# A change to a kernel

A Trainium2 kernel in raw Bass. Each change is traced through the code before it is run; then its result is given, and at the end why.

## The inputs

From the reference program:

~~~python
D_MODEL = 2048
BATCH = 1
SEQ = 512
DEPTH = 1
CHUNK = 64
N_MIXERS = 2
EPS = 1e-6
SSM_EXPAND = 2
D_INNER = SSM_EXPAND * D_MODEL
SSM_HEADDIM = 64
SSM_HEADS = D_INNER // SSM_HEADDIM
SSM_GROUPS = 8
SSM_HEADS_PER_GROUP = SSM_HEADS // SSM_GROUPS
SSM_STATE = 128
SSM_CONV = 4
SSD_CHUNK = CHUNK
CONV_DIM = D_INNER + 2 * SSM_GROUPS * SSM_STATE
SSM_IN = D_INNER + CONV_DIM + SSM_HEADS
DT_MIN = 1e-3
DT_MAX = 1e-1
POOL_EXPAND = 2
D_POOL = POOL_EXPAND * D_MODEL
POOL_WINDOWS = (2, 4, 8, 16)
POOL_GROUPS = len(POOL_WINDOWS)
POOL_GROUP_DIM = D_POOL // POOL_GROUPS
D_MIX = D_MODEL
D_RNN = D_MIX // 2
RNN_BLOCKS = 16
RNN_BLOCK = D_RNN // RNN_BLOCKS
CONV_WIDTH = 4
LRU_C = 8.0
MLA_HEADS = 8
QK_NOPE = 128
QK_ROPE = 64
V_HEAD = 128
D_ATT = MLA_HEADS * V_HEAD
Q_LORA = 512
KV_LORA = 512
ROPE_THETA = 10000.0
Q_BLOCK = 128
IN_SPLITS = (D_RNN, D_RNN, Q_LORA, KV_LORA, QK_ROPE, D_ATT)
D_IN = D_RNN + D_RNN + Q_LORA + KV_LORA + QK_ROPE + D_ATT
ADA_SCALE = 0.5
def setup_inputs(seed=0):
    out = dict(first_inputs(seed))
    for name, value in second_inputs(seed + 1).items():
        if name != "x":
            out[name + "_2"] = value
    return out
def setup_inputs(seed=0):
    import zlib
    import numpy as np
    out = dict(_drawn_inputs(seed))
    spreads = {}
    factors = {'ssm_conv_b': 5.634,
     'b_ada_2': 5.668,
     'conv_b_2': 8.0,
     'b_rg_a_2': 200.0,
     'b_rg_x_2': 64.0,
     'q_a_norm_2': 8.0,
     'w_uq_2': 3.723,
     'kv_a_norm_2': 8.0,
     'q_norm_nope_2': 8.0,
     'q_norm_rope_2': 8.0,
     'k_norm_nope_2': 8.0,
     'k_norm_rope_2': 8.0,
     'w_rg_a_2': 2.772}
    for name, (base, spread) in spreads.items():
        noise = np.random.default_rng([zlib.crc32(name.encode()), seed]).standard_normal(out[name].shape)
        drawn = base * np.exp(spread * noise) if base else spread * noise
        out[name] = __import__('jax').numpy.asarray(drawn.astype(out[name].dtype))
    for name, factor in factors.items():
        out[name] = (out[name] * factor).astype(out[name].dtype)
    return out
~~~

## The kernel

This version passes the check below. Parts that the changes do not touch are left out, as marked.

~~~python
from contextlib import ExitStack
import numpy as np
import concourse.bass as bass
from concourse import mybir
F32 = mybir.dt.float32
F32R = mybir.dt.float32r
I32 = mybir.dt.int32
ALU = mybir.AluOpType
ACT = mybir.ActivationFunctionType
AX_X = mybir.AxisListType.X
P = 128
SEQ = 512
NT = SEQ // P
D = 2048
KB = D // P
EPS = 1e-6
D_INNER = 4096
GROUPS = 8
HPG = 8
HD = 64
HEADS = GROUPS * HPG
STATE = 128
TAPS = 4
CONV_DIM = D_INNER + 2 * GROUPS * STATE
CONV_BLOCKS = CONV_DIM // P
# ... lines 26 to 28 left out
RING = 4
UKT = 4
UCOL = 256
UNIT = UKT * UCOL
# ... lines 33 to 39 stand in the diff
ROW_LN, ROW_QA, ROW_KVA = 96, 112, 116
ROW_NORM = 224
ROW_CONV_B = 256
ROW_SHIFT_B, ROW_SCALE_B = 304, 320
ROW_CONV2_W, ROW_CONV2_B, ROW_LRU = 336, 368, 376
ROW_RG_A, ROW_RG_X, ROW_C = 384, 392, 400
# ... lines 46 to 56 left out
TKT, TCOL = 2, 512
OUT1_UPP = D_INNER // P // TKT
Y_HALF = D_INNER // P // 2
# ... lines 60 to 74 stand in the diff
    return L_OUT1 + (unit - U_OUT1) // RING + (unit > U_OUT1)
LRU_STEPS = 18
PAIR_STEPS = 21
# ... lines 78 to 83 stand in the diff
        self.eng, self.sem, self.n, self.base = eng, sem, 0, 0
    def done(self, instruction):
        instruction.then_inc(self.sem, 1)
        self.n += 1
    def wait(self, behind=0):
        self.eng.wait_ge(self.sem, self.base + (self.n - behind))
# ... lines 90 to 98 left out
def build_program(nc, x, ln_g, final_g, ssm_w_in, ssm_conv_w, ssm_conv_b, ssm_dt_bias, ssm_a_log, ssm_d,
# ... lines 100 to 103 left out
    with ctx:
        sem_names = {}
        def sem(name):
            assert name not in sem_names
            sem_names[name] = ctx.enter_context(nc.semaphore(name))
            return sem_names[name]
        def sb(name, shape, dt=F32, scope=ctx):
            return scope.enter_context(nc.sbuf_tensor(name, shape, dt))
        cs_rows = nc.dram_tensor("cs_rows", (HEADS, SEQ), F32).ap()
# ... lines 113 to 115 left out
        ps = ctx.enter_context(nc.psum_tensor("ps", [P, 8, 512], F32))
        w_raw = sb("w_raw", [P, RING, UNIT])
        w_hi = sb("w_hi", [P, RING, UNIT], F32R)
        w_lo = sb("w_lo", [P, RING, UNIT], F32R)
        ident = sb("ident", [P, P])
        ones = sb("ones", [P, P])
        cols = sb("cols", [P, 4 * P])
# ... lines 123 to 133 left out
        hn_hi = sb("hn_hi", [P, KB, SEQ], F32R, scope1)
        hn_lo = sb("hn_lo", [P, KB, SEQ], F32R, scope1)
        xraw = sb("xraw", [P, 6, 3 + SEQ], F32, scope1)
        tri = sb("tri", [P, P], F32, scope1)
        halves = sb("halves", [2, P], F32, scope1)
        d2 = sb("d_pairs", [2, HEADS // 2], F32, scope1)
        dcol = sb("dcol", [P, HEADS // 2], F32, scope1)
        convc = sb("convc", [P, TAPS + 1, CONV_BLOCKS], F32, scope1)
        prep = sb("prep", [P, 3 * NT, HEADS], F32, scope1)
        silu_c = sb("silu_c", [P, KB], F32, scope1)
        th_c = sb("th_c", [P, KB], F32, scope1)
        scope_x = ExitStack()
        xt = sb("xt", [P, NT, D], F32, scope_x)
        xjunk = sb("xjunk", [P, D], F32, scope_x)
        vrows = sb("vrows", [P, 4, P], F32, scope_x)
        xss = sb("xss", [P, NT], F32, scope_x)
        xrs = sb("xrs", [P, NT], F32, scope_x)
# ... lines 151 to 157 stand in the diff
        xst = sb("xst", [P, GB, SEQ], F32, scope_g)
        th = sb("th", [P, 2, 2, SEQ], F32, scope_g)
# ... lines 160 to 181 left out
        y_parts = [[sb(f"y_{what}{i}", [P, Y_HALF, SEQ], F32R, scope_o) for what in ("hi", "lo")]
                   for i in range(1)]
        y_in = sb("y_in", [P, 2, 2, SEQ], F32, scope_o)
        y_parts += [[sb(f"y_{what}{i}", [P, Y_HALF, SEQ], F32R, scope_o) for what in ("hi", "lo")]
                    for i in range(1, 2)]
# ... lines 187 to 248 left out
        consts_made = sem("consts_made")
        rows_zeroed = sem("rows_zeroed")
        small_landed = sem("small_landed")
        x_landed = [sem(f"x_landed{t}") for t in range(NT)]
        xss_ready = sem("xss_ready")
        x_std_ready = sem("x_std_ready")
        x_normed = sem("x_normed")
        cols_turned = sem("cols_turned")
        cols_ready = sem("cols_ready")
        c_tanh_ready = sem("c_tanh_ready")
        x_turned = sem("x_turned")
        hn_hi_ready = sem("hn_hi_ready")
        hn_lo_ready = sem("hn_lo_ready")
        raw_landed = [sem(f"raw_landed{s}") for s in range(RING)]
        hi_ready = sem("hi_ready")
        lo_ready = sem("lo_ready")
# ... lines 265 to 274 stand in the diff
        cs_turned = sem("cs_turned")
# ... lines 276 to 282 stand in the diff
        z_tanh_ready = sem("z_tanh_ready")
# ... lines 284 to 302 left out
        ada_used = sem("ada_used")
# ... lines 304 to 396 left out
        x1_tok = x1_rows.rearrange("(t p) n -> p t n", p=P)
# ... lines 398 to 404 stand in the diff
        def walk(eng, body, steps=None, per=0):
            body(0, False, True)
            with eng.Fori(1, GROUPS) as g:
# ... lines 408 to 410 left out
            if steps:
                steps.leave(GROUPS - 1, per)
# ... lines 413 to 418 stand in the diff
                n = ap.shape[0]
                sp.dma_start(vrows[r:r + n, t, :], ap).then_inc(small_landed, 16)
# ... lines 421 to 428 stand in the diff
            rows(ROW_CONV_B, ssm_conv_b[0].rearrange("(b c) -> b c", c=P))
            rows(ROW_SHIFT_B, b_ada_2[0, 0:2 * D].rearrange("(b c) -> b c", c=P))
            rows(ROW_CONV2_W, conv_w_2[0].rearrange("k (b c) -> (k b) c", c=P))
            rows(ROW_CONV2_B, conv_b_2[0].rearrange("(b c) -> b c", c=P))
            rows(ROW_LRU, lru_lambda_2[0].rearrange("(b c) -> b c", c=P))
# ... lines 434 to 446 stand in the diff
                for u in range(GU):
                    p, kq = divmod(u, UPP)
# ... lines 449 to 452 left out
                    if p == 0:
                        loads = [(dst[:, :, h * P:(h + 1) * P], src,
                                  g * P + 2 * D_INNER + h * GROUPS * P, P) for h in range(2)]
                    elif p == 3:
                        loads = [(dst[:, k:k + 2, :], src[:, k:k + 2, :], g * GB * P, UCOL) for k in (2, 0)]
# ... lines 458 to 468 stand in the diff
                        used = sp.snap(g * KB + k - 1) if prev else k - 1
# ... lines 470 to 475 left out
            def load(unit, slot, view, src):
                sp.wait_ge(lo_ready, unit)
                sp.dma_start(view, src).then_inc(raw_landed[slot], 16)
# ... lines 479 to 481 left out
            def out1_units(i, us):
                fixed = isinstance(i, int)
                at = i * TCOL if fixed else sp.snap(i * TCOL)
                for u in us:
                    if fixed and u < RING:
                        sp.wait_ge(lo_ready, U_OUT1 + u - RING + 1)
                        for k in range(TKT):
                            sp.dma_start(tok_view(w_raw, u)[:, k, :], w_rows[:, u * TKT + k, 0:TCOL]
                                         ).then_inc(raw_landed[u], 16)
# ... lines 491 to 499 left out
            def load_x1(i):
                fixed = isinstance(i, int)
                at = i * TCOL if fixed else sp.snap(i * TCOL)
                n = i * 16 + 16
                sp.wait_ge(x1_free, n if fixed else sp.snap(n))
# ... lines 505 to 513 left out
            for j in range(Y_HALF // 2, Y_HALF):
                if j == Y_LAST:
                    sp.wait_ge(y_stored, GROUPS * 16)
# ... lines 517 to 519 left out
            sp.wait_ge(yt_free, GROUPS + 1)
            sp.sem_inc(x1_free, 16)
            sp.dma_start(gateb[:], final_g.partition_broadcast(P)).then_inc(gateb_landed, 16)
# ... lines 523 to 535 left out
            sp.wait_ge(unit_used, U_RNN - OUT1_UPP // 2)
# ... lines 537 to 540 left out
            sp.wait_ge(unit_used, U_RNN - 2)
            sp.wait_ge(ada_stored, 16 * GROUPS)
# ... lines 543 to 545 left out
            sp.dma_start(rt_i[:], positions_2[0].rearrange("(t p) -> p t", p=P),
                         allow_slow_non_contiguous=True).then_inc(rope_in_landed, 16)
            sp.dma_start(invf[:], inv_freq.partition_broadcast(P)).then_inc(rope_in_landed, 16)
            sp.wait_ge(x1g_ready, NT * OUT_PANELS)
            sp.dma_start(gateb[:], b_ada_2[0, 2 * D:].partition_broadcast(P)).then_inc(gateb_landed, 16)
            with sp.Fori(1, RNN_PANELS) as i:
                load_panel(i, i * UPP + U_RNN, i * UCOL)
            with sp.Fori(0, QKV_PANELS) as i:
# ... lines 554 to 560 stand in the diff
            ukv_rows = w_ukv_2[0].rearrange("(k p) n -> p k n", p=P)
            with sp.Fori(0, PAIRS) as i:
                for u in range(4):
                    cols_, rows_ = (2 * QH, uq_rows) if u < 2 else (TCOL, ukv_rows)
# ... lines 565 to 569 left out
            def out2_units(i, us):
                fixed = isinstance(i, int)
# ... lines 572 to 576 left out
            def out2_rest(i):
                fixed = isinstance(i, int)
# ... lines 579 to 581 left out
                sp.dma_start(xo[:], x1_tok[:, :, bass.ds(at, TCOL)]).then_inc(xo_landed, 16)
                out2_units(i, range(RING, OUT2_UPP))
            out2_units(0, range(RING))
            sp.wait_ge(unit_used, U_OUT2)
# ... lines 586 to 592 left out
        def _(pool):
            st = Steps(pool, pool_step)
            nc.gpsimd.memset(vrows[:], 0.0).then_inc(rows_zeroed, 1)
# ... lines 596 to 605 left out
            st.done(nc.gpsimd.affine_select(out=halves[:], in_=halves[:], compare_op=ALU.is_ge, fill=0.0,
                                            base=HD - 1, pattern=[[-1, P]], channel_multiplier=HD))
            st.wait()
# ... lines 609 to 617 stand in the diff
                pool.dma_start(csb[:, c % 2, :, :], src.partition_broadcast(P)).then_inc(csb_landed[c % 2], 16)
# ... lines 619 to 621 left out
            def body(g, prev, cur):
# ... lines 623 to 631 left out
                if cur:
                    pool.wait_ge(ada_used, g * KB + KB)
# ... lines 634 to 652 left out
            pool.wait_ge(h_lo_ready, KB)
# ... lines 654 to 664 left out
            pool.wait_ge(unit_used, U_PAIR)
# ... lines 666 to 677 left out
            with pool.Fori(0, PAIRS) as g:
# ... lines 679 to 695 left out
                nc.gpsimd.tensor_tensor(qpe[:, :, :, 0:ROPE // 2], rt[0][:], rt[1][:], ALU.subtract)
                nc.gpsimd.tensor_tensor(qpe[:, :, :, ROPE // 2:], rt[2][:], rt[3][:], ALU.add
                                        ).then_inc(rope_turned, 1)
# ... lines 699 to 745 stand in the diff
                nc.scalar.activation(xraw[:, 2 * j:2 * j + 2, 3:], ps[:, b:b + 2, :], ACT.Copy
# ... lines 747 to 754 left out
                nc.scalar.activation(th[:, j % 2, :, :], src, ACT.Tanh).then_inc(conv_tanh_ready, 1)
# ... lines 756 to 767 stand in the diff
            def chunk_exps(gp, c):
                act.wait_ge(wa_ready, gp * NQ + c + 1)
                nc.scalar.activation(we[:], wa[:], ACT.Exp).then_inc(we_ready, 1)
                act.wait_ge(seg_ready, gp * NQ + c + 1)
                nc.scalar.activation(seg[:], seg[:], ACT.Exp).then_inc(decay_ready, 1)
            def body(g, prev, cur):
                gp = g - 1
# ... lines 775 to 783 stand in the diff
                    if prev and u in (3, 6, 9, 12):
# ... lines 785 to 795 left out
            def split_hi(unit, slot, landed):
                act.wait_ge(raw_landed[slot], landed * 16)
                act.wait_ge(unit_used, unit - RING + 1)
                nc.scalar.activation(w_hi[:, slot, :], w_raw[:, slot, :], ACT.Copy).then_inc(hi_ready, 1)
# ... lines 800 to 802 left out
            def y_hi(j):
                for b in (2 * j, 2 * j + 1):
                    if b % 2 == 0:
                        act.wait_ge(y_in_landed[j % 2], 16 * (j // 2 + 1))
                    if b == 0:
# ... lines 808 to 815 stand in the diff
                if j == Y_HALF // 2 + 1:
                    act.wait_ge(gated, GROUPS)
                    nc.scalar.activation(gz[:], yt[:], ACT.Square).then_inc(y_squared, 1)
                if j == Y_LAST - 1:
                    act.wait_ge(yt_free, GROUPS + 1)
# ... lines 821 to 823 left out
            nc.scalar.activation(yrs, yrs, ACT.Sqrt).then_inc(ysq_std_ready, 1)
            def x1_squares(i):
# ... lines 826 to 834 left out
                act.dma_start(x1_tok[:, :, bass.ds(i * TCOL, TCOL)], x1p[:]).then_inc(x1_free, 16)
# ... lines 836 to 847 left out
            for n, r in ((1, x1rs), (2, x1rr)):
                act.wait_ge(x1_mean_ready, n)
                nc.scalar.activation(r, r, ACT.Sqrt).then_inc(x1_std_ready, 1)
# ... lines 851 to 917 left out
            def pair(g, prev, cur):
                gp = g - 1
                for k in range(8):
# ... lines 921 to 949 left out
                    if cur and k == 5:
                        act.wait_ge(nrm_ready, g + 1)
                        nc.scalar.activation(nrm[:], nrm[:], ACT.Sqrt).then_inc(nrm_std_ready, 1)
                if cur:
                    act.wait_ge(pair_turned, g + 1)
                    nc.scalar.activation(qt[:], ps[:, 0:2, :], ACT.Copy, scale=gain_c[:, 0:1])
                    nc.scalar.activation(kt[:], ps[:, 2:4, :], ACT.Copy, scale=gain_c[:, 1:2]).then_inc(qk_ready, 1)
                    act.wait_ge(pe_turned, g + 2)
                    nc.scalar.activation(qpt[:], ps[:, 4, :], ACT.Copy).then_inc(qk_ready, 1)
# ... lines 959 to 963 left out
            act.wait_ge(unit_used, U_OUT2)
            for b in range(KB):
                src = xr[:, b, :] if b < 8 else ga[:, b - 8, :]
                nc.scalar.activation(y2_hi[:, b, :], src, ACT.Copy).then_inc(y2_hi_ready, 1)
            def out2_panel(i, last):
# ... lines 969 to 972 left out
                if last:
                    for t in range(NT):
                        act.wait_ge(o_ready, i + t + 1)
                        act.dma_start(out_tok[:, t, i * TCOL:(i + 1) * TCOL], oo[:, t, :]).then_inc(out_stored, 16)
                    return
                act.wait_ge(o_ready, i + 1)
                act.dma_start(out_tok[:, :, bass.ds(i * TCOL, TCOL)], oo[:]).then_inc(out_stored, 16)
# ... lines 980 to 982 left out
            act.wait_ge(out_stored, 16 * (OUT_PANELS + NT))
# ... lines 984 to 1036 stand in the diff
                st.wait()
                st.done(nc.vector.tensor_tensor(s1[:], s1[:], e[:], ALU.mult))
# ... lines 1039 to 1055 left out
            def take_cs():
                dve.wait_ge(cs_summed, 1)
                nc.vector.tensor_copy(prep[:, NT:2 * NT, :], ps[:, 4, 0:NT * HEADS].rearrange(
# ... lines 1059 to 1065 stand in the diff
                st.done(nc.vector.tensor_copy(gd[:], dcol[:, bass.ds(gp * GB, GB)]))
            def conv_constants(g):
                st.done(nc.vector.tensor_copy(gconv[:, :, 0:2], convc[:, :, D_INNER // P:].rearrange(
                    "p k (j g) -> p k j g", g=GROUPS)[:, :, :, bass.ds(g, 1)].rearrange("p k j g -> p k (j g)")))
                st.done(nc.vector.tensor_copy(gconv[:, :, 2:6], convc[:, :, bass.ds(g * GB, GB)]))
            def ada_rows(g, k):
                dve.wait_ge(ada_landed[k % 2], (g * (KB // 2) + k // 2 + 1) * 16)
# ... lines 1073 to 1078 left out
                dve.wait_ge(ada_used, g * KB + k)
# ... lines 1080 to 1170 left out
            def body(g, prev, cur):
                gp = g - 1
                if prev:
                    group_constants(gp)
                    st.wait()
# ... lines 1176 to 1186 stand in the diff
                    if prev and u == 0:
                        z_silu(gp, 1)
                        if not cur:
                            dve.wait_ge(z_acc_freed, 3 * GROUPS)
# ... lines 1191 to 1216 left out
            def split_lo(unit, slot):
                dve.wait_ge(hi_ready, unit + 1)
                nc.vector.tensor_tensor(w_lo[:, slot, :], w_raw[:, slot, :], w_hi[:, slot, :].bitcast(F32),
                                        ALU.subtract).then_inc(lo_ready, 1)
            def out1_lo(i, u):
                split_lo(i * OUT1_UPP + (U_OUT1 + u), u % RING)
            def y_lo(j):
                for b in (2 * j, 2 * j + 1):
                    dve.wait_ge(y_hi_ready, b + 1)
                    nc.vector.scalar_tensor_tensor(y_block(b, 1), y_in[:, j % 2, b % 2, :],
                                                   cols[:, ROW_NORM + b:ROW_NORM + b + 1],
                                                   y_block(b, 0).bitcast(F32), ALU.mult, ALU.subtract
# ... lines 1229 to 1236 stand in the diff
                    dve.wait_ge(yt_ready, GROUPS * NQ)
                    nc.vector.tensor_tensor(yt[:], yt[:], gz[:], ALU.mult).then_inc(gated, 1)
                if j == Y_HALF // 2 + 2:
                    dve.wait_ge(yt_free, GROUPS)
# ... lines 1241 to 1249 left out
            mean_eps(yrs, ps[:, 4, 0:NT], D_INNER, 4 * EPS).then_inc(ysq_mean_ready, 1)
# ... lines 1251 to 1253 left out
            def x1_panel(i):
                dve.wait_ge(x_in_landed, i * 16 + 16)
                for t in range(NT):
                    if t < NT - 1:
                        dve.wait_ge(d_bank_done, i * (NT - 1) + t + 1)
                    else:
                        dve.wait_ge(unit_used, i * OUT1_UPP + (U_OUT1 + OUT1_UPP))
# ... lines 1261 to 1589 left out
            dve.wait_ge(y2_lo_ready, KB)
            dve.sem_inc(out_stored, 16)
            def out2_panel(i, last):
                for u in range(OUT2_UPP):
                    if u == OUT2_UPP - 1:
                        dve.wait_ge(xo_landed, i * 16 + 16)
                        dve.wait_ge(out_stored, i * 16 + 16)
                        for t in range(NT):
                            if t < NT - 1:
                                dve.wait_ge(z_bank_done, i * (NT - 1) + t + 1)
                            else:
                                dve.wait_ge(unit_used, i * OUT2_UPP + (U_OUT2 + OUT2_UPP))
# ... lines 1602 to 1615 left out
            out2_panel(OUT_PANELS - 1, True)
# ... lines 1617 to 1656 stand in the diff
                    mm = nc.tensor.matmul(ps[:, 4, t * HEADS:(t + 1) * HEADS], tri[:], dtv[5][:, t, :],
# ... lines 1658 to 1664 left out
            def project(g, u):
                p, kq = divmod(u, UPP)
                s = u % RING
                if kq == 0:
                    if p == 0:
                        if not isinstance(g, int) or g:
# ... lines 1671 to 1677 stand in the diff
                    for k in range(UKT):
                        kb = kq * UKT + k
                        w = [unit_ap(r, s)[:, k, n * P:(n + 1) * P] for r in (w_hi, w_lo)]
# ... lines 1681 to 1684 left out
                mm.then_inc(unit_used, 1)
# ... lines 1686 to 1715 left out
            def body(g, prev, cur):
                gp = g - 1
# ... lines 1718 to 1726 stand in the diff
                    if prev and u in (3, 6, 9, 12):
# ... lines 1728 to 1732 left out
            def tok_unit(unit_wait, slot, n, lhs, kb0, first, last, freed=None, done=None):
                pe.wait_ge(lo_ready, unit_wait)
# ... lines 1735 to 1744 left out
                mm.then_inc(unit_used, 1)
# ... lines 1746 to 1787 left out
            def panels(part, unit, count, lru=None):
                with pe.Fori(0, count) as i:
                    for u in range(UPP):
                        pe.wait_ge(lo_ready, i * UPP + (unit + u + 1))
                        if part == 0:
                            pe.wait_ge(h_lo_ready, (u + 1) * UKT)
# ... lines 1794 to 1803 left out
                        mm.then_inc(unit_used, 1)
# ... lines 1805 to 1813 left out
            panels(1, U_RNN + 16, 4)
# ... lines 1815 to 1821 stand in the diff
                    w = [unit_ap(r, u, ROPE)[:, k, :] for r in (w_hi, w_lo)]
                    mm = three(ps[0:ROPE, 0, :], *w, h_hi[:, kb, :], h_lo[:, kb, :], kb == 0, kb == KB - 1)
                mm.then_inc(unit_used, 1)
# ... lines 1825 to 1948 left out
~~~

## The check

Each version is built for the chip and then run in the instruction-level simulator with its race detector on. The run must end, and the outputs must be finite and agree with the reference within bounds. A version can fail by a data race, a semaphore race, a deadlock, NaN or inf, wrong values, a read of memory that it has not written, or a refusal by the build. The simulator fills memory that was never written with NaN and refuses most reads of bytes that still belong to an earlier tile.

## Change 1, to the kernel above

~~~diff
--- before.py
+++ after.py
@@ -33,7 +33,7 @@
 UPP = KB // UKT
 PANELS = 5
 GU = PANELS * UPP
-DT_UNITS = KB // UKT
+KR_UNITS = KB // UKT
 ADA = 3 * D
 ADA_COLS = ADA // GROUPS
 ROW_CONV_W = (0, 48, 128, 176)
@@ -60,15 +60,15 @@
 Y_LAST = (D_INNER // P - GB) // 2
 OUT2_UPP = KB // TKT
 OUT_PANELS = D // TCOL
-U_OUT1 = DT_UNITS + GROUPS * GU
-L_OUT1 = 1 + GROUPS * (GU // RING + 2)
+U_OUT1 = GROUPS * GU
+L_OUT1 = GROUPS * (GU // RING + 2)
 AHEAD = 2
 U_RNN = U_OUT1 + OUT_PANELS * OUT1_UPP
 RNN_PANELS, QKV_PANELS, GA_PANELS = 8, 4, 4
 U_QKV = U_RNN + RNN_PANELS * UPP
 U_GA = U_QKV + QKV_PANELS * UPP
 U_KR = U_GA + GA_PANELS * UPP
-U_PAIR = U_KR + DT_UNITS
+U_PAIR = U_KR + KR_UNITS
 U_OUT2 = U_PAIR + PAIRS * 4
 U_END = U_OUT2 + OUT_PANELS * OUT2_UPP
 def landed_before(unit):
@@ -78,6 +78,8 @@
 ROUND = 1.5 * 2 ** 23
 PI32 = 3.1415925
 TURN = (6.28125, 2.0 ** -9 - 2.0 ** -16, 2 * np.pi - 6.28125 - 2.0 ** -9 + 2.0 ** -16)
+X_BANKS = 6
+X_EARLY = 5
 LAST_SCAN = (1, 2, 4, 5, 7, 8, 10, 11)
 class Steps:
     def __init__(self, eng, sem):
@@ -151,7 +153,10 @@
         bias_b = sb("bias_b", [P, HEADS], F32, scope_x)
         alog_b = sb("alog_b", [P, HEADS], F32, scope_x)
         dtv = [sb(f"dtv{i}", [P, NT, HEADS], F32, scope_x) for i in range(6)]
-        cs_t = sb("cs_t", [HEADS, SEQ], F32, scope_x)
+        dt_raw = sb("dt_raw", [P, KB, HEADS], F32, scope_x)
+        dt_w = sb("dt_w", [P, KB, 2, HEADS], F32R, scope_x)
+        dt_t = sb("dt_t", [P, SEQ], F32, scope_x)
+        cs_t = dt_t[0:HEADS, :]
         scope_x.close()
         scope_g = ExitStack()
         bct = sb("bct", [P, 2, SEQ], F32, scope_g)
@@ -265,10 +270,11 @@
         unit_used = sem("unit_used")
         dve_step = sem("dve_step")
         pool_step = sem("pool_step")
+        dt_landed = sem("dt_landed")
+        dt_w_ready = sem("dt_w_ready")
         dt_taken = sem("dt_taken")
         dt_turned = sem("dt_turned")
-        dt_abs_ready = sem("dt_abs_ready")
-        dt_exp_ready = sem("dt_exp_ready")
+        softplus_ready = sem("softplus_ready")
         adt_ready = sem("adt_ready")
         cs_summed = sem("cs_summed")
         cs_ready = sem("cs_ready")
@@ -276,7 +282,6 @@
         cs_t_ready = sem("cs_t_ready")
         cs_stored = sem("cs_stored")
         ecs_ready = sem("ecs_ready")
-        pads_zeroed = sem("pads_zeroed")
         x_acc_freed = sem("x_acc_freed")
         z_half_done = sem("z_half_done")
         z_acc_freed = sem("z_acc_freed")
@@ -398,7 +403,7 @@
         out_tok = out[0].rearrange("(t p) n -> p t n", p=P)
         w_in_rows = ssm_w_in[0].rearrange("(k p) n -> p k n", p=P)
         w_ada_rows = w_ada_2[0].rearrange("(k p) n -> p k n", p=P)
-        SMALL = 19
+        SMALL = 16
         def unit_ap(ring, slot, cols_=UCOL):
             return ring[:, slot, 0:UKT * cols_].rearrange("p (k n) -> p k n", k=UKT)
         block = ctx.enter_context(nc.Block())
@@ -413,6 +418,8 @@
             body(GROUPS, True, False)
         @block.sync
         def _(sp):
+            for t in range(NT):
+                sp.dma_start(xt[:, t, :], x[0, t * P:(t + 1) * P, :]).then_inc(x_landed[t], 16)
             sp.wait_ge(rows_zeroed, 1)
             def rows(start, ap):
                 t, r = divmod(start, P)
@@ -421,8 +428,6 @@
             for k in range(TAPS):
                 rows(ROW_CONV_W[k], ssm_conv_w[0, k].rearrange("(b c) -> b c", c=P))
             rows(ROW_LN, ln_g[0].rearrange("(b c) -> b c", c=P))
-            for t in range(NT):
-                sp.dma_start(xt[:, t, :], x[0, t * P:(t + 1) * P, :]).then_inc(x_landed[t], 16)
             rows(ROW_QA, q_a_norm_2[0].rearrange("(b c) -> b c", c=P))
             rows(ROW_KVA, kv_a_norm_2[0].rearrange("(b c) -> b c", c=P))
             rows(ROW_NORM, ssm_norm_g[0].rearrange("(b c) -> b c", c=P))
@@ -434,13 +439,12 @@
             rows(ROW_RG_A, b_rg_a_2[0].rearrange("(b c) -> b c", c=P))
             rows(ROW_RG_X, b_rg_x_2[0].rearrange("(b c) -> b c", c=P))
             rows(ROW_C, c_2[0].rearrange("(b c) -> b c", c=P))
-            sp.dma_start(bias_b[:], ssm_dt_bias[0].partition_broadcast(P)).then_inc(small_landed, 16)
-            sp.dma_start(alog_b[:], ssm_a_log[0].partition_broadcast(P)).then_inc(small_landed, 16)
-            sp.dma_start(d2[:], ssm_d[0].rearrange("(b h) -> h b", h=2),
-                         allow_slow_non_contiguous=True).then_inc(small_landed, 16)
-            for u in range(DT_UNITS):
-                sp.dma_start(unit_ap(w_raw, u, HEADS), w_in_rows[:, u * UKT:(u + 1) * UKT,
-                             D_INNER + CONV_DIM:]).then_inc(raw_landed[u], 16)
+            def load_dt():
+                sp.dma_start(dt_raw[:], w_in_rows[:, :, D_INNER + CONV_DIM:]).then_inc(dt_landed, 16)
+                sp.dma_start(bias_b[:], ssm_dt_bias[0].partition_broadcast(P)).then_inc(dt_landed, 16)
+                sp.dma_start(alog_b[:], ssm_a_log[0].partition_broadcast(P)).then_inc(dt_landed, 16)
+                sp.dma_start(d2[:], ssm_d[0].rearrange("(b h) -> h b", h=2),
+                             allow_slow_non_contiguous=True).then_inc(dt_landed, 16)
             def body(g, prev, cur):
                 if not cur:
                     return
@@ -458,11 +462,14 @@
                     else:
                         at = (D_INNER if p < 3 else 0) + (p - 1) % 2 * UCOL
                         loads = [(dst, src, g * GB * P + at, UCOL)]
-                    wait = sp.snap(g * GU + u + DT_UNITS - RING + 1) if prev else u + DT_UNITS - RING + 1
+                    wait = sp.snap(g * GU + u - RING + 1) if prev else u - RING + 1
                     loads = [(to, rows_, sp.snap(at) if prev else at, n) for to, rows_, at, n in loads]
-                    sp.wait_ge(lo_ready, wait)
+                    if prev or u >= RING:
+                        sp.wait_ge(lo_ready, wait)
                     for to, rows_, at, n in loads:
                         sp.dma_start(to, rows_[:, :, bass.ds(at, n)]).then_inc(raw_landed[s], 16)
+                    if not prev and u == RING - 1:
+                        load_dt()
                     k = u - AHEAD
                     if 0 <= k < KB:
                         ada_at = sp.snap(g * ADA_COLS) if prev else 0
@@ -554,7 +561,7 @@
                 load_panel(i, i * UPP + U_QKV, i * UCOL + COL_QKV)
             with sp.Fori(0, GA_PANELS) as i:
                 load_panel(i, i * UPP + U_GA, i * UCOL + COL_GA)
-            for u in range(DT_UNITS):
+            for u in range(KR_UNITS):
                 load(U_KR + u - RING + 1, u, unit_ap(w_raw, u, ROPE),
                      w2_rows[:, u * UKT:(u + 1) * UKT, COL_KR:COL_KR + ROPE])
             uq_rows = w_uq_2[0].rearrange("(k p) n -> p k n", p=P)
@@ -609,9 +616,9 @@
             st.done(nc.gpsimd.memset(ysq[:], 0.0))
             st.wait()
             pool.sem_inc(consts_made, 1)
-            nc.gpsimd.memset(xraw[:], 0.0).then_inc(pads_zeroed, 1)
+            nc.gpsimd.memset(xraw[:], 0.0).then_inc(consts_made, 1)
             pool.wait_ge(cs_t_ready, 1)
-            pool.dma_start(cs_rows, cs_t[:]).then_inc(cs_stored, 16)
+            pool.dma_start(cs_rows, cs_t).then_inc(cs_stored, 16)
             pool.wait_ge(cs_stored, 16)
             def load_cs(g, c):
                 src = cs_rows[bass.ds(g * HPG, HPG), c * Q:(c + 1) * Q]
@@ -699,47 +706,52 @@
             st.leave(PAIRS, 6)
         @block.scalar
         def _(act):
+            act.wait_ge(consts_made, 1)
+            nc.scalar.activation(th_c[:], ones[:, 0:KB], ACT.Sqrt)
+            def x_std(t):
+                act.wait_ge(dve_step, (1, 2, 4, 6)[t])
+                nc.scalar.activation(xrs[:, t:t + 1], xrs[:, t:t + 1], ACT.Sqrt).then_inc(x_std_ready, 1)
             for t in range(NT):
                 act.wait_ge(x_landed[t], 16)
                 if t:
                     act.wait_ge(xss_ready, t)
                 nc.scalar.activation(xjunk[:], xt[:, t, :], ACT.Square, accum_out=xss[:, t:t + 1]
                                      ).then_inc(xss_ready, 1)
-            act.wait_ge(dve_step, 1)
-            nc.scalar.activation(xrs[:], xrs[:], ACT.Sqrt).then_inc(x_std_ready, 1)
+                if t:
+                    x_std(t - 1)
+            x_std(NT - 1)
+            def hi(g, u):
+                s = u % RING
+                fixed = isinstance(g, int)
+                ahead = u // GU
+                n = u % GU
+                act.wait_ge(raw_landed[s], (g * 7 + 7 * ahead + 2 + n // RING + n // (3 * UPP)) * 16)
+                if not fixed or g or u >= RING:
+                    act.wait_ge(unit_used, g * GU + u - RING + 1)
+                nc.scalar.activation(w_hi[:, s, :], w_raw[:, s, :], ACT.Copy).then_inc(hi_ready, 1)
             act.wait_ge(cols_ready, 1)
+            for kb in range(KB):
+                if kb % UKT == 0 and kb // UKT < AHEAD:
+                    hi(0, kb // UKT)
+                act.wait_ge(x_turned, kb + 1)
+                nc.scalar.activation(hn_hi[:, kb, :], ps[:, 2 + kb % X_BANKS, :], ACT.Copy,
+                                     scale=cols[:, ROW_LN + kb:ROW_LN + kb + 1]).then_inc(hn_hi_ready, 1)
             nc.scalar.activation(th_c[:], cols[:, ROW_C:ROW_C + KB], ACT.Tanh, scale=0.5
                                  ).then_inc(c_tanh_ready, 1)
-            def hi(g, u):
-                s = u % RING
-                before = g * GU + u + DT_UNITS if g is not None else u
-                if g is None:
-                    act.wait_ge(raw_landed[s], 16)
-                    n = UKT * HEADS
-                else:
-                    ahead = u // GU
-                    n = u % GU
-                    act.wait_ge(raw_landed[s], (g * 7 + 7 * ahead + 1 + 2 + n // RING + n // (3 * UPP)) * 16)
-                    act.wait_ge(unit_used, before - RING + 1)
-                    n = UNIT
-                nc.scalar.activation(w_hi[:, s, 0:n], w_raw[:, s, 0:n], ACT.Copy).then_inc(hi_ready, 1)
-            for u in range(DT_UNITS):
-                hi(None, u)
-            for kb in range(KB):
-                act.wait_ge(x_turned, kb + 1)
-                nc.scalar.activation(hn_hi[:, kb, :], ps[:, kb % 8, :], ACT.Copy,
-                                     scale=cols[:, ROW_LN + kb:ROW_LN + kb + 1]).then_inc(hn_hi_ready, 1)
-            act.wait_ge(pads_zeroed, 1)
+            act.wait_ge(consts_made, 2)
+            def dt_hi():
+                act.wait_ge(dt_landed, 16 * 4)
+                nc.scalar.activation(dt_w[:, :, 0, :], dt_raw[:], ACT.Copy).then_inc(dt_w_ready, 1)
             def dt_exp():
-                act.wait_ge(dt_abs_ready, 1)
+                act.wait_ge(softplus_ready, 1)
                 nc.scalar.activation(dtv[1][:], dtv[1][:], ACT.Exp, scale=-1.0)
-                nc.scalar.activation(alog_b[:], alog_b[:], ACT.Exp).then_inc(dt_exp_ready, 1)
+                nc.scalar.activation(alog_b[:], alog_b[:], ACT.Exp).then_inc(softplus_ready, 1)
             def cs_exp():
                 act.wait_ge(cs_ready, 1)
                 nc.scalar.activation(prep[:, 2 * NT:3 * NT, :], prep[:, NT:2 * NT, :], ACT.Exp
                                      ).then_inc(ecs_ready, 1)
             def take_raw(g, j):
-                act.wait_ge(unit_used, g * GU + (j + 1) * UPP + DT_UNITS)
+                act.wait_ge(unit_used, g * GU + (j + 1) * UPP)
                 if not isinstance(g, int) or g:
                     act.wait_ge(conv_summed, g * 3)
                 b = 2 * (j % 2)
@@ -756,12 +768,12 @@
             def z_tanh(g, j):
                 act.wait_ge(conv_done, g * 3 + 2 + j)
                 if j == 0:
-                    act.wait_ge(unit_used, g * GU + (4 + j) * UPP + DT_UNITS)
+                    act.wait_ge(unit_used, g * GU + (4 + j) * UPP)
                     nc.scalar.activation(th[:, 1, :, :], ps[:, 2:4, :], ACT.Tanh, scale=0.5).then_inc(z_tanh_ready, 1)
                     return
                 for b in range(2):
                     if b:
-                        act.wait_ge(unit_used, g * GU + (4 + j) * UPP + DT_UNITS)
+                        act.wait_ge(unit_used, g * GU + (4 + j) * UPP)
                     else:
                         act.wait_ge(z_half_done, g + 1)
                     nc.scalar.activation(th[:, 0, b, :], ps[:, b, :], ACT.Tanh, scale=0.5).then_inc(z_tanh_ready, 1)
@@ -775,9 +787,11 @@
                 for u in range(GU):
                     if cur:
                         hi(g, u + AHEAD)
-                    if not prev and u == 0:
+                    if not prev and u == 1:
+                        dt_hi()
+                    if not prev and u == 6:
                         dt_exp()
-                    if not prev and u == 3:
+                    if not prev and u == 9:
                         cs_exp()
                     if prev and u == 0:
                         z_tanh(gp, 1)
@@ -808,8 +822,6 @@
                         act.wait_ge(unit_used, U_OUT1)
                     nc.scalar.activation(y_block(b, 0), y_in[:, j % 2, b % 2, :], ACT.Copy,
                                          scale=cols[:, ROW_NORM + b:ROW_NORM + b + 1]).then_inc(y_hi_ready, 1)
-            for u in range(AHEAD):
-                hi(0, u)
             walk(act, body)
             act.wait_ge(yt_ready, GROUPS * NQ)
             for j in range(Y_HALF // 2, Y_HALF):
@@ -984,53 +996,73 @@
         @block.vector
         def _(dve):
             st = Steps(dve, dve_step)
-            dve.wait_ge(xss_ready, NT)
-            st.done(nc.vector.tensor_scalar(xrs[:], xss[:], 1.0 / D, EPS, ALU.mult, ALU.add))
-            dve.wait_ge(x_std_ready, 1)
-            st.done(nc.vector.reciprocal(xrs[:], xrs[:]))
-            st.wait()
-            for t in range(NT):
-                nc.vector.tensor_scalar(xt[:, t, :], xt[:, t, :], xrs[:, t:t + 1], None, ALU.mult
-                                        ).then_inc(x_normed, 1)
+            def x_var(t):
+                dve.wait_ge(xss_ready, t + 1)
+                st.done(nc.vector.tensor_scalar(xrs[:, t:t + 1], xss[:, t:t + 1], 1.0 / D, EPS, ALU.mult, ALU.add))
+            def x_scale(t):
+                dve.wait_ge(x_std_ready, t + 1)
+                st.done(nc.vector.reciprocal(xrs[:, t:t + 1], xrs[:, t:t + 1]))
+                st.wait()
+                for n in range(NT if t == NT - 1 else 1):
+                    size = TCOL if t == NT - 1 else D
+                    at = slice(n * size, (n + 1) * size)
+                    nc.vector.tensor_scalar(xt[:, t, at], xt[:, t, at], xrs[:, t:t + 1], None, ALU.mult
+                                            ).then_inc(x_normed, 1)
+            x_var(0)
+            for t in range(1, NT):
+                x_var(t)
+                x_scale(t - 1)
             dve.wait_ge(cols_turned, 1)
             nc.vector.tensor_copy(cols[:], ps[:, 7, :]).then_inc(cols_ready, 1)
-            dve.wait_ge(cols_turned, 2)
-            st.done(nc.vector.tensor_copy(dcol[:], ps[:, 6, 0:HEADS // 2]))
+            x_scale(NT - 1)
             dve.wait_ge(cols_ready, 1)
-            for k in range(TAPS + 1):
-                at = ROW_CONV_W[k] if k < TAPS else ROW_CONV_B
-                st.done(nc.vector.tensor_scalar(convc[:, k, :], cols[:, at:at + CONV_BLOCKS], 0.5, None, ALU.mult))
-            dve.wait_ge(c_tanh_ready, 1)
-            st.done(nc.vector.scalar_tensor_tensor(silu_c[:], th_c[:], 1.0, cols[:, ROW_C:ROW_C + KB],
-                                                   ALU.add, ALU.mult))
-            st.wait()
-            st.done(nc.vector.tensor_scalar(silu_c[:], silu_c[:], 0.5, None, ALU.mult))
+            def conv_and_c():
+                for k in range(TAPS + 1):
+                    at = ROW_CONV_W[k] if k < TAPS else ROW_CONV_B
+                    st.done(nc.vector.tensor_scalar(convc[:, k, :], cols[:, at:at + CONV_BLOCKS], 0.5, None,
+                                                    ALU.mult))
+                dve.wait_ge(c_tanh_ready, 1)
+                st.done(nc.vector.scalar_tensor_tensor(silu_c[:], th_c[:], 1.0, cols[:, ROW_C:ROW_C + KB],
+                                                       ALU.add, ALU.mult))
+                st.wait()
+                st.done(nc.vector.tensor_scalar(silu_c[:], silu_c[:], 0.5, None, ALU.mult))
+                st.wait()
             def lo(g, u):
                 s = u % RING
-                n = UKT * HEADS if g is None else UNIT
-                dve.wait_ge(hi_ready, u + 1 if g is None else g * GU + u + DT_UNITS + 1)
-                nc.vector.tensor_tensor(w_lo[:, s, 0:n], w_raw[:, s, 0:n], w_hi[:, s, 0:n].bitcast(F32),
+                dve.wait_ge(hi_ready, g * GU + u + 1)
+                nc.vector.tensor_tensor(w_lo[:, s, :], w_raw[:, s, :], w_hi[:, s, :].bitcast(F32),
                                         ALU.subtract).then_inc(lo_ready, 1)
-            for u in range(DT_UNITS):
-                lo(None, u)
             for kb in range(KB):
+                if kb % UKT == 0 and kb // UKT < AHEAD:
+                    lo(0, kb // UKT)
                 dve.wait_ge(hn_hi_ready, kb + 1)
-                nc.vector.scalar_tensor_tensor(hn_lo[:, kb, :], ps[:, kb % 8, :],
+                nc.vector.scalar_tensor_tensor(hn_lo[:, kb, :], ps[:, 2 + kb % X_BANKS, :],
                                                cols[:, ROW_LN + kb:ROW_LN + kb + 1],
                                                hn_hi[:, kb, :].bitcast(F32), ALU.mult, ALU.subtract
                                                ).then_inc(hn_lo_ready, 1)
             v, e, s1, s2, pl, adt = dtv
-            dve.wait_ge(unit_used, DT_UNITS)
-            nc.vector.tensor_copy(cs_t[:], ps[0:HEADS, 0, :]).then_inc(dt_taken, 1)
-            dve.wait_ge(dt_turned, 1)
-            for t in range(NT):
-                st.done(nc.vector.tensor_tensor(v[:, t, :], ps[:, 4, t * HEADS:(t + 1) * HEADS], bias_b[:], ALU.add))
-            st.wait()
-            st.done(nc.vector.tensor_scalar(e[:], v[:], -1.0, None, ALU.mult))
-            st.wait()
-            nc.vector.tensor_tensor(e[:], e[:], v[:], ALU.max).then_inc(dt_abs_ready, 1)
+            conv_and_c()
+            def dt_lo():
+                dve.wait_ge(dt_w_ready, 1)
+                nc.vector.tensor_tensor(dt_w[:, :, 1, :], dt_raw[:], dt_w[:, :, 0, :].bitcast(F32), ALU.subtract
+                                        ).then_inc(dt_w_ready, 1)
+            def take_dt():
+                dve.wait_ge(dt_turned, 1)
+                nc.vector.tensor_copy(dt_t[:], ps[:, 4, :]).then_inc(dt_taken, 1)
+            def dt_abs():
+                dve.wait_ge(dt_turned, 2)
+                sums = ps[:, 5, :].rearrange("p (t k h) -> p t k h", t=NT, k=2)
+                st.done(nc.vector.tensor_copy(dcol[:], ps[:, 6, 0:HEADS // 2]))
+                st.done(nc.vector.tensor_tensor(v[:], sums[:, :, 0, :], bias_b[:].unsqueeze(1).broadcast_to(
+                    [P, NT, HEADS]), ALU.add))
+                st.wait()
+                st.done(nc.vector.tensor_tensor(v[:], v[:], sums[:, :, 1, :], ALU.add))
+                st.wait()
+                st.done(nc.vector.tensor_scalar(e[:], v[:], -1.0, None, ALU.mult))
+                st.wait()
+                nc.vector.tensor_tensor(e[:], e[:], v[:], ALU.max).then_inc(softplus_ready, 1)
             def softplus():
-                dve.wait_ge(dt_exp_ready, 1)
+                dve.wait_ge(softplus_ready, 2)
                 st.done(nc.vector.tensor_scalar(s1[:], e[:], 2.0, None, ALU.add))
                 st.wait()
                 st.done(nc.vector.reciprocal(s1[:], s1[:]))
@@ -1059,7 +1091,7 @@
                     "p (t h) -> p t h", t=NT)).then_inc(cs_ready, 1)
             def take_cs_rows():
                 dve.wait_ge(cs_turned, 1)
-                nc.vector.tensor_copy(cs_t[:], ps[0:HEADS, 5, :]).then_inc(cs_t_ready, 1)
+                nc.vector.tensor_copy(cs_t, ps[0:HEADS, 5, :]).then_inc(cs_t_ready, 1)
                 dve.wait_ge(ecs_ready, 1)
             def group_constants(gp):
                 st.done(nc.vector.tensor_copy(gprep[:], prep[:, :, bass.ds(gp * HPG, HPG)]))
@@ -1176,11 +1208,17 @@
                 for u in range(GU):
                     if cur:
                         lo(g, u + AHEAD)
-                    if not prev and u == 0:
+                    if not prev and u == 1:
+                        dt_lo()
+                    if not prev and u == 4:
+                        take_dt()
+                    if not prev and u == 6:
+                        dt_abs()
+                    if not prev and u == 7:
                         softplus()
-                    if not prev and u == 2:
+                    if not prev and u == 9:
                         take_cs()
-                    if not prev and u == 4:
+                    if not prev and u == 11:
                         take_cs_rows()
                     if not prev and u == 15:
                         dve.wait_ge(cs_stored, 16)
@@ -1229,8 +1267,6 @@
                                                    ).then_inc(y_lo_ready, 1)
             def mean_eps(out_, in_, n, eps=EPS):
                 return nc.vector.tensor_scalar(out_, in_, 1.0 / n, eps, ALU.mult, ALU.add)
-            for u in range(AHEAD):
-                lo(0, u)
             walk(dve, body, st, 46)
             for j in range(Y_HALF // 2, Y_HALF):
                 if j == Y_HALF // 2 + 1:
@@ -1617,40 +1653,52 @@
         @block.tensor
         def _(pe):
             pe.wait_ge(consts_made, 1)
-            for kb in range(KB):
-                if kb < 1:
-                    pe.wait_ge(x_normed, NT)
-                if kb >= 8:
-                    pe.wait_ge(hn_lo_ready, kb - 7)
-                if kb == 6:
-                    pe.wait_ge(small_landed, SMALL * 16)
-                    for t in range(4):
-                        mm = nc.tensor.transpose(ps[:, 7, t * P:(t + 1) * P], vrows[:, t, :], ident[:])
-                    mm.then_inc(cols_turned, 1)
-                    nc.tensor.matmul(ps[:, 6, 0:HEADS // 2], halves[:], d2[:], start=True, stop=True
-                                     ).then_inc(cols_turned, 1)
-                    pe.wait_ge(dve_step, 3)
-                    pe.wait_ge(cols_ready, 1)
+            def turn_x(t, kb):
+                return nc.tensor.transpose(ps[:, 2 + kb % X_BANKS, t * P:(t + 1) * P],
+                                           xt[:, t, kb * P:(kb + 1) * P], ident[:])
+            def turn_block(kb):
+                if kb >= X_BANKS:
+                    pe.wait_ge(hn_lo_ready, kb - X_BANKS + 1)
+                pe.wait_ge(x_normed, NT + kb // (KB // NT))
                 for t in range(NT):
-                    mm = nc.tensor.transpose(ps[:, kb % 8, t * P:(t + 1) * P], xt[:, t, kb * P:(kb + 1) * P], ident[:])
+                    mm = turn_x(t, kb)
                 mm.then_inc(x_turned, 1)
+            for t in range(NT - 1):
+                pe.wait_ge(x_normed, t + 1)
+                for kb in range(X_EARLY):
+                    turn_x(t, kb)
+            pe.wait_ge(small_landed, SMALL * 16)
+            for t in range(4):
+                mm = nc.tensor.transpose(ps[:, 7, t * P:(t + 1) * P], vrows[:, t, :], ident[:])
+            mm.then_inc(cols_turned, 1)
+            for kb in range(X_EARLY):
+                pe.wait_ge(x_normed, NT + kb // (KB // NT))
+                turn_x(NT - 1, kb).then_inc(x_turned, 1)
+            pe.wait_ge(cols_ready, 1)
+            for kb in range(X_EARLY, 2 * UKT):
+                turn_block(kb)
             def three(out_, a_hi, a_lo, b_hi, b_lo, start, stop):
                 nc.tensor.matmul(out_, a_hi, b_hi, start=start, stop=False)
                 nc.tensor.matmul(out_, a_hi, b_lo, start=False, stop=False)
                 return nc.tensor.matmul(out_, a_lo, b_hi, start=False, stop=stop)
-            for u in range(DT_UNITS):
-                pe.wait_ge(lo_ready, u + 1)
-                pe.wait_ge(hn_lo_ready, max((u + 1) * UKT, 9))
-                for k in range(UKT):
-                    kb = u * UKT + k
-                    w = [unit_ap(r, u, HEADS)[:, k, :] for r in (w_hi, w_lo)]
-                    mm = three(ps[0:HEADS, 0, :], *w, hn_hi[:, kb, :], hn_lo[:, kb, :], kb == 0, kb == KB - 1)
-                mm.then_inc(unit_used, 1)
-            pe.wait_ge(dt_taken, 1)
-            for t in range(NT):
-                mm = nc.tensor.transpose(ps[:, 4, t * HEADS:(t + 1) * HEADS], cs_t[:, t * P:(t + 1) * P],
-                                         ident[0:HEADS, 0:HEADS])
-            mm.then_inc(dt_turned, 1)
+            def project_dt():
+                pe.wait_ge(dt_w_ready, 2)
+                for kb in range(KB):
+                    if kb:
+                        nc.tensor.matmul(ps[0:HEADS, 4, :], dt_w[:, kb - 1, 0, :], hn_lo[:, kb - 1, :],
+                                         start=False, stop=False)
+                    if kb == KB - 1:
+                        nc.tensor.matmul(ps[0:HEADS, 4, :], dt_w[:, kb, 0, :], hn_lo[:, kb, :],
+                                         start=False, stop=False)
+                    mm = nc.tensor.matmul(ps[:, 4, :], dt_w[:, kb, :, :].rearrange("p k h -> p (k h)"),
+                                          hn_hi[:, kb, :], start=kb == 0, stop=kb == KB - 1)
+                mm.then_inc(dt_turned, 1)
+            def turn_dt():
+                pe.wait_ge(dt_taken, 1)
+                for t in range(NT):
+                    nc.tensor.transpose(ps[:, 5, t * P:(t + 1) * P], dt_t[:, t * P:(t + 1) * P], ident[:])
+                nc.tensor.matmul(ps[:, 6, 0:HEADS // 2], halves[:], d2[:], start=True, stop=True
+                                 ).then_inc(dt_turned, 1)
             def sum_cs():
                 for t in range(NT):
                     pe.wait_ge(adt_ready, t + 1)
@@ -1671,7 +1719,9 @@
                             pe.wait_ge(z_acc_freed, g * 3 - 1)
                     elif p >= 2:
                         pe.wait_ge(x_acc_freed, g * 3 + p - 1)
-                pe.wait_ge(lo_ready, g * GU + u + DT_UNITS + 1)
+                pe.wait_ge(lo_ready, g * GU + u + 1)
+                if isinstance(g, int) and g == 0 and u < UPP:
+                    pe.wait_ge(hn_lo_ready, (u + 1) * UKT)
                 for n in range(2):
                     if u == 0 and n == 1 and (not isinstance(g, int) or g):
                         pe.wait_ge(z_acc_freed, g * 3)
@@ -1718,9 +1768,16 @@
                 for u in range(GU):
                     if cur:
                         project(g, u)
-                    if not prev and u == 1:
+                    if not prev and u < 2:
+                        for kb in range((u + 2) * UKT, (u + 3) * UKT):
+                            turn_block(kb)
+                    if not prev and u == 3:
+                        project_dt()
+                    if not prev and u == 5:
+                        turn_dt()
+                    if not prev and u == 8:
                         sum_cs()
-                    if not prev and u == 3:
+                    if not prev and u == 10:
                         turn_cs()
                     if prev and u in (1, 4, 7, 10):
                         chunk_turn(gp, u // 3)
@@ -1815,7 +1872,7 @@
             panels(2, U_QKV, 4, 0)
             panels(3, U_GA, 4, 4)
             pe.wait_ge(f_bank_freed, 34)
-            for u in range(DT_UNITS):
+            for u in range(KR_UNITS):
                 pe.wait_ge(lo_ready, U_KR + u + 1)
                 for k in range(UKT):
                     kb = u * UKT + k
~~~

### Trace

1. The hunks in order.
 - Constants: `DT_UNITS` becomes `KR_UNITS`; `U_OUT1 = GROUPS * GU` (160, was 164); `L_OUT1` is 56; `X_BANKS = 6`, `X_EARLY = 5`.
 - Buffers: `dt_raw`, `dt_w`, `dt_t` in `scope_x`; `cs_t` is rows 0..63 of `dt_t`.
 - Semaphores: `dt_landed`, `dt_w_ready`, `softplus_ready` new; `pads_zeroed` folded into `consts_made`; `SMALL = 16`.
 - SP: x first, `load_dt` after unit 3, the first four unit loads unwaited.
 - Pool: the xraw memset raises `consts_made`; the store uses `cs_t`.
 - ACT: a Sqrt into `th_c`, per-tile `x_std`, `hi` without dt units, `dt_hi` at u=1, `dt_exp` at 6, `cs_exp` at 9.
 - DVE: per-tile `x_var`/`x_scale`, `dt_lo` at u=1, `take_dt` 4, `dt_abs` 6, `softplus` 7, `take_cs` 9, `take_cs_rows` 11.
 - PE: early transposes in banks 2..7, blocks 8..15 inside group 0, `project_dt` (bank 4), `turn_dt` (banks 5, 6), `sum_cs` at 8, `turn_cs` at 10.

2. Step counts. DVE steps run: `x_var(0)`=1, `x_var(1)`=2, reciprocal 0 =3, `x_var(2)`=4, reciprocal 1 =5, `x_var(3)`=6. ACT waits `(1, 2, 4, 6)[t]`, each exactly the write of its own xrs column. ACT does Square 0, Square 1, `x_std(0)`; DVE's `x_scale(0)` needs only that. No cycle. The in-place scale of xt follows `x_std_ready` t+1, raised behind Square t on strict-FIFO ACT.

3. x_normed: tiles 0..2 give 1, 2, 3; tile 3 gives 4..7, one for each 512 columns. `NT + kb // (KB // NT)` gives 4 for kb 0..3, 5 for kb 4, 7 for kb 15: the right quarter each time.

4. Banks of the x transposes. kb 0..4 use banks 2..6, cols use 7, kb 5 uses 7 after `pe.wait_ge(cols_ready, 1)`. kb 6 in bank 2 waits `hn_lo_ready` 1; kb 12 in bank 2 waits 7, kb 6's reader; kb 15 in bank 5 waits 10, kb 9's reader. Does panel 1 (banks 2, 3) hit kb 12 or 13 still being read? `project(0, 3)` waits `hn_lo_ready` 16 before u=4, so no. Bank 4 for dt held kb 14, covered by the same wait.

5. Can the interleaving of group 0 deadlock at the start? `project(0, 0)` needs `lo_ready` 1 and `hn_lo_ready` 4. ACT runs `hi(0, 0)` before kb 0, and it waits raw_landed[0] at 2*16, met by the two p=0 loads, which SP issues without a wait. DVE does `lo(0, 0)` at kb 0 and `lo(0, 1)` at kb 4. PE turns kb 5..7 before; kb 6 and 7 need only `hn_lo_ready` 1 and 2. `project(0, 1)` needs 8 blocks, all turned. Then kb 8..11 come after u=0 and 12..15 after u=1, so the DVE loop ends without needing unit 2. Unit 2 is split at body u=0.

6. Cols path: `cols_turned` follows the tile-2 transposes, which need `x_normed` 3; DVE has issued `x_scale(2)` before waiting `cols_turned`. `small_landed`: 4 conv rows, LN, QA, KVA, NORM, CONV_B, SHIFT_B, CONV2_W, CONV2_B, LRU, RG_A, RG_X, C make 16. It closes.

7. Ring counts. In `hi`, n=0..3 gives 2, n=4..7 gives 3, n=8..11 gives 4, n=12 gives 2+3+1=6, n=16 gives 7; SP makes 2, 1, 1, 2, 1 DMAs. The next group adds 7. At g=7, u+AHEAD=20 expects 49+7+2=58, equal to 56 plus the two `out1_units` DMAs. 160 mod 4 is 0, as 164 was, so slots stay. `unit_used` waits are skipped only for u<4, where w_hi has no earlier reader.

8. dt weights. `load_dt` raises `dt_landed` four times; `dt_hi` waits the full 64. No wait at an intermediate value exists; by the Trainium skill's DMA page such a value does not tell which bytes have landed. SP reaches u=3 with no `lo_ready` wait. d2 and bias_b reach PE and DVE behind `dt_w_ready`, which stems from that wait. `dt_w_ready` goes 1 (ACT) then 2 (DVE, after waiting 1), so no race.

9. `project_dt` arithmetic. The 128-column stationary operand is hi in columns 0..63 and lo in 64..127, giving rows 0..63 = hi·hn_hi and 64..127 = lo·hn_hi. The 64-row matmuls add hi·hn_lo for kb-1, and kb=15 gets its own. Does a 64-row matmul with start=False disturb the group? The opening full matmul with start=True covers all four quadrants; by the PSUM page later writes accumulate where bits are set. All sixteen terms appear once and the last matmul stops the group.

10. `turn_dt`: four 128x128 transposes fill bank 5 as (t, k, h) = 4·2·64. `dt_abs` reads k=0 with bias, then k=1, one PSUM input per instruction, `st.wait()` between. dcol reads bank 6 after `dt_turned` 2. `sum_cs` writes bank 4 after PE waited `dt_taken`. `turn_cs` writes bank 5 after `adt_ready`, which follows the DVE reads. `take_cs_rows` overwrites dt_t rows after the transposes finished (`dt_turned` 2).

11. Middle of group 0. DVE u=4 `take_dt` needs PE u=3; PE u=5 needs DVE u=4; DVE u=6 needs PE u=5. ACT u=6 runs `hi(0, 8)` then `dt_exp`; DVE's `lo(0, 8)` precedes `dt_abs`, so each gets its input. PE u=8 needs softplus of DVE u=7; DVE u=9 needs it. PE u=10 precedes DVE u=11, and `cs_exp` at ACT u=9 needs DVE u=9. The chain only goes forward. Pool sits at `cs_t_ready` until DVE u=11; whether DVE waits on Pool earlier is in left-out lines, and no printed one does before `cs_stored` at u=15.

12. `consts_made`: `pool.sem_inc` comes before the memset is issued, so 1 is always the constants and 2 the pads. ACT's early Sqrt into th_c precedes Square 0; ACT later waits `xss_ready` 1, so the Tanh rewrite is ordered.

13. Reused memory: scope_g lies over scope_x. xt is read by PE until kb 15, but take_raw waits `unit_used` 4, raised behind all transposes, so th, bct and xst are safe; DVE enters the body only after 16 blocks. New dt buffers sit about 49.7 to 64.0 KB into scope_x, past th, which ends at 20 KB. Which later buffers lie there is left out. The SP ada load at u=2 now goes out with no `lo_ready` wait; its buffer's allocation is left out too. If that buffer lay in scope_g it could race. Space: the printed buffers sum to about 199.6 KB of 213 KB; the hidden ones prevent a total.

14. Weighing. No fault follows from the printed lines. The riskiest access is the bank 2..7 reuse with panel 1 and dt, closed by `pe.wait_ge(hn_lo_ready, (u + 1) * UKT)` at u=3. Remaining doubt is memory overlay (a race) or space in left-out allocations. The forecast is a pass.

Verdict before the run: it passes the check (chance of passing: 73 in 100).

### Result

The version passed the check. It also gave the right result on a Trainium2 chip.

## Why change 1 passed

A near version failed with a data race:

~~~text
RaceCondition: Single-core race (core 0)
READ(silu_c) without proper synchronization with prior op WRITE(silu_c) which is DVE instruction #41, but this READ is only synchronized with DVE instructions through #40.
Prior Instruction I-2588 : DVE TensorScalarPtr wait:S[dve_step]>=14 out=[dt.float32@silu_c_set:[[16, 128], [1, 16]]] in=[dt.float32@silu_c_set:[[16, 128], [1, 16]], 0.5] op0=AluOpType.mult reverse0=False op1=AluOpType.bypass reverse1=False apply_transpose=False is_tensor_scalar_addr=False is_scalar_tensor_tensor=False is_tensor_tensor_scan=False negate_second_output=False  update:S[dve_step]++1
[cut]
~~~

From that version to this one:

~~~diff
--- before.py
+++ after.py
@@ -1027,4 +1027,5 @@
                 st.wait()
                 st.done(nc.vector.tensor_scalar(silu_c[:], silu_c[:], 0.5, None, ALU.mult))
+                st.wait()
             def lo(g, u):
                 s = u % RING
@@ -1684,8 +1685,12 @@
                 pe.wait_ge(dt_w_ready, 2)
                 for kb in range(KB):
-                    nc.tensor.matmul(ps[:, 4, :], dt_w[:, kb, :, :].rearrange("p k h -> p (k h)"), hn_hi[:, kb, :],
-                                     start=kb == 0, stop=False)
-                    mm = nc.tensor.matmul(ps[0:HEADS, 4, :], dt_w[:, kb, 0, :], hn_lo[:, kb, :], start=False,
-                                          stop=kb == KB - 1)
+                    if kb:
+                        nc.tensor.matmul(ps[0:HEADS, 4, :], dt_w[:, kb - 1, 0, :], hn_lo[:, kb - 1, :],
+                                         start=False, stop=False)
+                    if kb == KB - 1:
+                        nc.tensor.matmul(ps[0:HEADS, 4, :], dt_w[:, kb, 0, :], hn_lo[:, kb, :],
+                                         start=False, stop=False)
+                    mm = nc.tensor.matmul(ps[:, 4, :], dt_w[:, kb, :, :].rearrange("p k h -> p (k h)"),
+                                          hn_hi[:, kb, :], start=kb == 0, stop=kb == KB - 1)
                 mm.then_inc(dt_turned, 1)
             def turn_dt():
~~~

The place where the near version broke was `silu_c`. DVE writes it in place with a 0.5 multiply, and it is read later. The message is cut before it names the reader, which is likely DVE in `ada_rows`, whose reading lines are left out.

Before the change that multiply had no wait of its own. The dt chain followed it before the loop, and the `st.wait()` after the four `v[:, t, :]` adds covered it. The change moves that chain into `dt_abs()` at u == 6, so the cover no longer comes before the loop.

The closing `st.wait()` in `conv_and_c()` replaces it. Step values: four variances and four reciprocals give 8, five conv scalings 13, the `scalar_tensor_tensor` 14, the 0.5 multiply 15. The near version's message shows exactly that multiply, with `wait:S[dve_step]>=14`, and a read synchronized only through #40 while the write is #41. The line that differs waits for 15.

The rule comes from the message and from the Trainium skill's VectorE page: the DRAIN does not make a same-engine read-after-write safe. The near version's other difference, the order of matmuls in `project_dt()`, touches no `silu_c`; what it alone would do is not run.

The trace in hindsight. The forecast was right. Steps 4 and 5 carry it: `hn_lo_ready`, and for kb 5 in bank 7 `cols_ready`, order the x transposes' reuse of banks 2 to 7, and the first units need no later split.

The trace is incomplete: it never tests `silu_c`, whose 0.5 multiply lost its covering `st.wait()` when the dt chain moved, the one fault a near run showed. Step 14 leaves only overlay and space as doubts.

Steps 11 and 13 rested partly on left-out lines: Pool before `cs_stored`, the ada buffer's place, and the allocations after `th`. The pass settles that this run met no deadlock, overlay race or lack of space.

To carry over. When a block of DVE work with `st.wait()` calls moves later, list the earlier DVE writes that those waits also covered, and check that each write still has a wait before its first read.
